# A change to a kernel

A Trainium2 kernel in raw Bass. Each change is traced through the code before it is run; then its result is given, and at the end why.

## The inputs

From the reference program:

~~~python
D_MODEL = 1024
BATCH = 1
SEQ = 2048
DEPTH = 1
MEM_LEN = 256
GLA_HEADS = 4
GLA_DK = D_MODEL // 16
GLA_DV = D_MODEL // 8
GLA_KW = GLA_HEADS * GLA_DK
GLA_WIDTH = GLA_HEADS * GLA_DV
GLA_GATE_RANK = 16
GLA_TAU = 16.0
GLA_CHUNK = 64
CONV_CH = D_MODEL // 4
CONV_WIDTH = 3
XA_HEADS = 4
XA_DH = D_MODEL // 16
XA_WIDTH = XA_HEADS * XA_DH
MIX_WIDTH = GLA_WIDTH + CONV_CH + XA_WIDTH
IN_SIZES = (GLA_KW, GLA_KW, GLA_WIDTH, GLA_WIDTH, GLA_GATE_RANK,
            CONV_CH, CONV_CH, CONV_CH, XA_WIDTH)
IN_COLS = sum(IN_SIZES)
D_FF = 4 * D_MODEL
LN_EPS = 1e-5
RMS_EPS = 1e-6
kernel_name = "hybrid_gla_shortconv_memxattn_deepnorm"
_drawn_inputs = setup_inputs
def setup_inputs(seed: int = 0) -> dict:
    key = jax.random.key(seed)
    ks = jax.random.split(key, 20)
    f32 = jnp.float32
    beta = (8.0 * DEPTH) ** -0.25
    def nrm(k, shape, scale):
        return jax.random.normal(k, shape, f32) * scale
    L = DEPTH
    return {
        "x": jax.random.normal(ks[0], (BATCH, SEQ, D_MODEL), f32),
        "mem": jax.random.normal(ks[1], (BATCH, MEM_LEN, D_MODEL), f32),
        "w_in": nrm(ks[2], (L, D_MODEL, IN_COLS), D_MODEL ** -0.5),
        "w_gate_up": nrm(ks[3], (L, GLA_GATE_RANK, GLA_KW), GLA_GATE_RANK ** -0.5),
        "b_gate": nrm(ks[4], (L, GLA_KW), 0.1),
        "conv_w": nrm(ks[5], (L, CONV_WIDTH, CONV_CH), CONV_WIDTH ** -0.5),
        "gla_norm_g": 1.0 + nrm(ks[6], (L, GLA_DV), 0.02),
        "w_mem_kv": nrm(ks[7], (L, D_MODEL, 2 * XA_WIDTH), D_MODEL ** -0.5),
        "w_out": nrm(ks[8], (L, MIX_WIDTH, D_MODEL), beta * MIX_WIDTH ** -0.5),
        "ln1_g": 1.0 + nrm(ks[9], (L, D_MODEL), 0.02),
        "ln1_b": nrm(ks[10], (L, D_MODEL), 0.02),
        "w_ff1": nrm(ks[11], (L, D_MODEL, D_FF), D_MODEL ** -0.5),
        "w_ff2": nrm(ks[12], (L, D_FF, D_MODEL), beta * D_FF ** -0.5),
        "ln2_g": 1.0 + nrm(ks[13], (L, D_MODEL), 0.02),
        "ln2_b": nrm(ks[14], (L, D_MODEL), 0.02),
    }
def setup_inputs(seed=0):
    import zlib
    import numpy as np
    out = dict(_drawn_inputs(seed))
    spreads = {}
    factors = {'b_gate': 6.1,
     'gla_norm_g': 22.899,
     'ln1_g': 2.734,
     'ln1_b': 2.766,
     'ln2_g': 7.522,
     'ln2_b': 7.883,
     'mem': 3.957,
     'w_mem_kv': 3.886}
    for name, (base, spread) in spreads.items():
        noise = np.random.default_rng([zlib.crc32(name.encode()), seed]).standard_normal(out[name].shape)
        drawn = base * np.exp(spread * noise) if base else spread * noise
        out[name] = __import__('jax').numpy.asarray(drawn.astype(out[name].dtype))
    for name, factor in factors.items():
        out[name] = (out[name] * factor).astype(out[name].dtype)
    return out
~~~

## The kernel

This version passes the check below. Parts that the changes do not touch are left out, as marked.

~~~python
from contextlib import ExitStack
import concourse.bass as bass
from concourse import mybir
F32 = mybir.dt.float32
F32R = mybir.dt.float32r
U8 = mybir.dt.uint8
ALU = mybir.AluOpType
ACT = mybir.ActivationFunctionType
AX_X = mybir.AxisListType.X
P = 128
BLK = 512
CH = 128
# ... lines 13 to 19 left out
RAW = 2
RING = 4
J_OUT_A, J_XQ, J_Q, J_OUT_B, J_K, J_C0, J_H0, J_V = 0, 4, 6, 8, 12, 14, 15, 16
# ... lines 23 to 42 left out
def hybrid_layer(nc, x, mem, w_in, w_gate_up, b_gate, conv_w, gla_norm_g, w_mem_kv, w_out,
                 ln1_g, ln1_b, w_ff1, w_ff2, ln2_g, ln2_b, normed, out):
    S, D = x.shape[1], x.shape[2]
    KT = D // P
    NBLK = S // BLK
# ... lines 48 to 51 left out
    assert (KT, NBLK, M, DFF) == (8, 4, 256, 4096)
    x_rows = x[0]
# ... lines 54 to 65 left out
    def slot_source(j):
        for half, j0 in ((0, J_OUT_A), (1, J_OUT_B)):
            if j0 <= j < j0 + 4:
                k = 2 * K_ORDER[j - j0]
                return wout_v[:, k:k + 2, 512 * half:512 * half + 512]
        if J_V <= j < J_V + 4:
            return win_v[:, 2 * (j - J_V):2 * (j - J_V) + 2, COL_V:COL_V + 512]
        return win_v[:, :, SLOT_COL[j]:SLOT_COL[j] + P]
    with ExitStack() as ctx:
        def sb(name, shape, dt=F32):
            return ctx.enter_context(nc.sbuf_tensor(name, shape, dt))
# ... lines 77 to 82 stand in the diff
        eps_ln = sb("eps_ln", [P, 1])
# ... lines 84 to 87 left out
        ff = Shared()
        ff.g1_col = sb("g1_col", [P, KT])
        ff.b1_col = sb("b1_col", [P, KT])
        ff.stats = sb("f_stats", [P, NT, 2, 6])
        ff.mvar = sb("f_mvar", [P, NT, 2])
        ff.rstd = sb("f_rstd", [P, NT])
        ff.nmean = sb("f_nmean", [P, NT])
        ones = sb("ones", [P, P])
        few = sb("few", [P, 28])
        with ExitStack() as at_x_piece:
            mk_low = at_x_piece.enter_context(nc.sbuf_tensor("mk_low", [P, 2, M], F32R))
        x_piece = sb("x_piece", [P, 1024])
        with ExitStack() as expand:
            def expand_sb(name, shape, dt=F32):
                return expand.enter_context(nc.sbuf_tensor(name, shape, dt))
# ... lines 103 to 112 left out
            with ExitStack() as late:
                ff.x_hi = late.enter_context(nc.sbuf_tensor("x_hi", [P, 4, 7, 512], F32R))
                ff.x_lo = late.enter_context(nc.sbuf_tensor("x_lo", [P, 4, 7, 512], F32R))
            with ExitStack() as early:
                early.enter_context(nc.sbuf_tensor("x_hi_first", [P, 3, 7, 512], F32R))
                x_ops2 = early.enter_context(nc.sbuf_tensor("x_ops2", [P, 2048], F32))
                early.enter_context(nc.sbuf_tensor("x_hi_rest", [P, 1536], F32))
                early.enter_context(nc.sbuf_tensor("x_lo_first", [P, 3, 7, 512], F32R))
                early.enter_context(nc.sbuf_tensor("x_lo_part", [P, 1560], F32))
                x_piece2 = early.enter_context(nc.sbuf_tensor("x_piece2", [P, 1024], F32))
# ... lines 123 to 125 left out
        with ExitStack() as contract:
            def contract_sb(name, shape, dt=F32):
                return contract.enter_context(nc.sbuf_tensor(name, shape, dt))
            contract_sb("expand_part", [P, 12288 + 3072])
            with ExitStack() as at_acc0:
                ff.held_hi = at_acc0.enter_context(nc.sbuf_tensor("held_hi", [P, 4, 1024], F32R))
                ff.held_lo = at_acc0.enter_context(nc.sbuf_tensor("held_lo", [P, 4, 1024], F32R))
# ... lines 133 to 137 left out
        rows = sb("rows", [P, 4, D])
# ... lines 139 to 158 left out
        with ExitStack() as at_gin:
            xq_low = at_gin.enter_context(nc.sbuf_tensor("xq_low", [P, 2, BLK], F32R))
        gin = sb("gin", [P, 2, BLK])
        with ExitStack() as at_y_raw:
            lowT = at_y_raw.enter_context(nc.sbuf_tensor("lowT", [6 * RANK, BLK], F32R))[:, :]
# ... lines 164 to 184 left out
        main_banks = ctx.enter_context(nc.psum_tensor("main", [P, RING, 512], F32))
        main = [main_banks[:, i, :] for i in range(RING)]
        sc_banks = ctx.enter_context(nc.psum_tensor("sc", [P, 2, 512], F32))
        sc = [sc_banks[:, i, :] for i in range(2)]
# ... lines 189 to 194 stand in the diff
        sc_done = [sem(f"sc_done{i}") for i in range(2)]
# ... lines 196 to 198 left out
        x_landed = [sem(f"x_landed{i}") for i in range(4)]
        res_landed = [sem(f"res_landed{i}") for i in range(4)]
# ... lines 201 to 207 stand in the diff
        low_hi_done, low_split, gate_hi = sem("low_hi_done"), sem("low_split"), sem("gate_hi")
# ... lines 209 to 216 left out
        ff.banks, ff.main_banks, ff.sc_banks = [sc[0], sc[1], ob, aux], main_banks, sc_banks
        ff.main, ff.xg_banks = main, [[sc[0], sc[1]], [ob, aux]]
        ff.col_landed = sem("col_landed")
        ff.x_blocks_landed, ff.x_turned = sem("x_blocks_landed"), sem("x_turned")
        ff.x_piece_landed = [sem(f"x_piece_landed{i}") for i in range(2)]
        ff.xg_done, ff.x_evac, ff.x_sum = sem("xg_done"), sem("x_evac"), sem("x_sum")
        ff.x_hi_done, ff.x_lo_done = sem("x_hi_done"), sem("x_lo_done")
        ff.w1_landed = [sem(f"w1_landed{i}") for i in range(4)]
        ff.w_sum, ff.slot_used = sem("w_sum"), sem("slot_used")
        ff.sem, ff.raw, ff.w_hi, ff.w_lo, ff.ident, ff.eps_ln = sem, raw, w_hi, w_lo, ident, eps_ln
# ... lines 227 to 238 stand in the diff
            eng.wait_ge(aux_done, AUX_USES * NBLK)
        def slot_n(t, j):
            if isinstance(t, int) and t == 0 and j < 8:
                return j
            return 28 * t - 4 + j
        def turn(t, j):
# ... lines 245 to 254 stand in the diff
            return (t, j + 4) if j + 4 < 28 else (t + 1, j + 4 - 28)
        def level_view(tile, s):
            return tile.rearrange("p (n w) -> p n w", w=2 * s)
        class Steps:
            def __init__(self, eng, semaphore, base):
                self.eng, self.semaphore, self.base, self.count = eng, semaphore, base, 0
# ... lines 261 to 263 left out
            def settle(self):
                self.eng.wait_ge(self.semaphore, self.base + self.count)
        @block.sync
        def _(sp):
            def load(t, j, source):
# ... lines 269 to 275 stand in the diff
            for m in range(2):
                sp.dma_start(mem_rows[m], mem[0, P * m:P * m + P, :]).then_inc(mem_landed[m], 16)
            def load_kv(i):
                src = wkv_v[:, :, P * i:P * i + P] if i < 2 else wkv_v[:, 4 * (i - 2):4 * (i - 2) + 4, 256:512]
# ... lines 280 to 286 stand in the diff
            load_kv(2)
# ... lines 288 to 290 left out
            load_first(3)
# ... lines 292 to 308 stand in the diff
            sp.dma_start(w1_block(ff.w_raw[2]), w1_source(w1_v, 0, 2)).then_inc(ff.w1_landed[2], 16)
        @block.gpsimd
        def _(pool):
# ... lines 312 to 319 left out
            for dst, src in ((low_raw, win_v[:, :, COL_LOW:COL_LOW + RANK]),
# ... lines 321 to 323 left out
                with nc.allow_non_contiguous_dma(reason="a few short rows, once"):
                    pool.dma_start(dst, src).then_inc(small_landed, 16)
            for c in range(2):
                with nc.allow_non_contiguous_dma(reason="a few short rows, once"):
# ... lines 328 to 346 left out
            def load_rows(t, j, landed):
                pool.nop(nofuse=True)
                pool.dma_start(rows[:, j, :], x_rows[bass.ds(BLK * t + P * j, P), :]).then_inc(landed[j], 16)
# ... lines 350 to 352 left out
            def store_normed(t, j):
# ... lines 354 to 367 stand in the diff
                    pool.wait_ge(stored[j], 16 * t)
# ... lines 369 to 373 left out
            for t in range(1, NBLK - 1):
                mixer_block(t, t + 1, x_landed)
# ... lines 376 to 385 left out
                pool.wait_ge(stored[j], 16 * NBLK)
# ... lines 387 to 392 stand in the diff
                    for k in range(4):
                        src = rows[:, j, P * (4 * b + k):P * (4 * b + k) + P]
                        ins = pe.transpose(sc[b][:, P * k:P * k + P], src, ident[:, :])
# ... lines 396 to 402 stand in the diff
                for k in (2 * q, 2 * q + 1):
                    ins = three(main[j % 4][:, :], hi[:, k, :], lo[:, k, :], xT_hi[:, k, :], xT_lo[:, k, :],
                                k == 0, k == KT - 1)
                if q == 3:
                    ins.then_inc(main_done, 1)
            def column_tile(t, j):
                for q in range(4):
                    column_quarter(t, j, q)
# ... lines 411 to 417 stand in the diff
                lo = w_lo[:, j % RING, :].rearrange("p (k n) -> p k n", k=2)
# ... lines 419 to 422 left out
                if i == 3:
                    ins.then_inc(main_done, 1)
                elif c == 3:
                    ins.then_inc(row_used, 1)
            def output_piece(t, j0, i, c):
                if j0 == J_OUT_A and c == 0:
# ... lines 429 to 438 left out
            def score(t, hp, c):
# ... lines 440 to 444 left out
                for l in range(7):
                    if l == 0:
                        k_side = kT[:, hp, tok]
                    elif l < 6:
# ... lines 449 to 507 left out
            def xattn_attend(t, j):
# ... lines 509 to 517 left out
                                            start=(m == 0), stop=(m == 1))
# ... lines 519 to 525 stand in the diff
                        if piece in X_BEFORE:
                            x_transposes(X_BEFORE.index(piece))
                        output_piece(t, J_OUT_A, piece // 4, piece % 4)
# ... lines 529 to 542 left out
                out_fill = [lambda i=i, c=c: output_piece(t, J_OUT_B, i, c) for i in range(4) for c in range(4)]
# ... lines 544 to 594 left out
                assert done == 32
            def mem_transposes(m, banks):
                pe.wait_ge(mem_landed[m], 16)
                for b, bank in enumerate(banks):
                    for k in range(4):
                        src = mem_rows[m][:, P * (4 * b + k):P * (4 * b + k) + P]
# ... lines 601 to 607 stand in the diff
                for k in range(KT):
                    hi = w_hi[:, i, P * k:P * k + P]
                    lo = w_lo[:, i, P * k:P * k + P]
                    ins = three(main[i][:, 0:M], hi, lo, y_hi[:, k, 0:M], y_lo[:, k, 0:M], k == 0, k == KT - 1)
                ins.then_inc(main_done, 1)
            def values(i, m):
                pe.wait_ge(lo_done, 3 + i)
                for k in range(4):
                    tok = slice(P * m, P * m + P)
                    ins = three(main[2 + m][:, 0:256], y_hi[:, 4 * i + k, tok], y_lo[:, 4 * i + k, tok],
                                w_hi[:, 2 + i, 256 * k:256 * k + 256], w_lo[:, 2 + i, 256 * k:256 * k + 256],
                                i == 0 and k == 0, i == 1 and k == 3)
                if i == 1:
                    ins.then_inc(main_done, 1)
# ... lines 622 to 648 left out
            for piece in range(32):
# ... lines 650 to 656 left out
                elif piece == X_PIECES[1]:
                    pe.wait_ge(ob_free, OB_USES * NBLK)
# ... lines 659 to 679 stand in the diff
                if slot_n(t, j) in (2, 3):
                    act.wait_ge(kv_landed[j - 2], 16)
                    act.activation(w_hi[:, j, :], kv_raw[j], ACT.Copy).then_inc(hi_done, 1)
                    return
                act.wait_ge(raw_landed[j % RAW], 16 * (raw_turn(t, j) + 1))
# ... lines 685 to 691 stand in the diff
                act.wait_ge(sc_done[b], uses + 1)
                act.activation(xT_hi[:, 4 * b:4 * b + 4, P * j:P * j + P],
                               sc[b][:, :].rearrange("p (k n) -> p k n", k=4), ACT.Copy).then_inc(xt_hi_done, 1)
            def gate_in(t, i):
                if i < 2 and isinstance(t, int) and t == 0:
# ... lines 697 to 703 left out
            def y_part(t, i):
                if i < 2:
                    if not (isinstance(t, int) and t == 0):
                        tile_done(t, J_OUT_B + 3)
# ... lines 708 to 777 left out
            def normalise(t, c, steps):
# ... lines 779 to 785 left out
                act.activation(rows[:, c, :], rows[:, c, :], ACT.Identity, scale=rstd[:, c:c + 1],
                               bias=nmean[:, c:c + 1]).then_inc(ln_out, 1)
            def mixer_block(t, with_out, steps):
                if with_out:
                    for j in range(4):
                        for b in range(2):
                            xT_part(8 * t + 4 + 2 * j + b, SC_USES * t + SC_FIRST + SC_XT + j, b, j)
                        if j > 0:
                            next_split(t, J_OUT_A + j - 1)
                    next_split(t, J_OUT_A + 3)
# ... lines 796 to 798 left out
                if not with_out:
                    split(0, J_Q)
                    split(0, J_Q + 1)
# ... lines 802 to 808 left out
                for j in range(4):
# ... lines 810 to 822 left out
                    elif with_out:
                        next_split(t, J_OUT_B + j - 1)
                    elif j >= 2:
# ... lines 826 to 833 left out
                if with_out:
                    next_split(t, J_OUT_B + 3)
# ... lines 836 to 904 left out
            def keys_copy(i):
                act.wait_ge(main_done, i + 1)
                act.activation(mkT[:, i, :], main[i][:, 0:M], ACT.Copy).then_inc(mk_hi_ready, 1)
            def values_copy(m):
                act.wait_ge(main_done, 3 + m)
# ... lines 910 to 914 left out
            split(0, 0)
            split(0, 1)
            x_part(0)
            split(0, 2)
            keys_copy(0)
            split(0, 3)
# ... lines 921 to 928 left out
            split(0, 4)
            split(0, 5)
# ... lines 931 to 935 left out
            assert steps.count == ACT_STEPS_FIRST, steps.count
            for t in range(1, NBLK):
                steps = Steps(act, act_step, ACT_STEPS_FIRST + ACT_STEPS * (t - 1))
                mixer_block(t, True, steps)
# ... lines 940 to 961 stand in the diff
            x_evacuate(act, ff, 5)
# ... lines 963 to 974 left out
            ff.normalise_row = lambda c: normalise(NBLK, c, steps)
# ... lines 976 to 987 stand in the diff
                dve.wait_ge(xt_hi_done, n + 1)
# ... lines 989 to 1035 left out
            def mask_scores(t, hp, c, steps):
                use = SC_USES * t + SC_FIRST + SC_GLA + 4 * hp + c + 1
                if isinstance(t, int) and t == 0 and hp == 0 and c == 0:
# ... lines 1039 to 1110 left out
            def output_tile(t, j0, half, c):
# ... lines 1112 to 1114 left out
                dst = rows[:, c, 512 * half:512 * half + 512]
# ... lines 1116 to 1151 left out
            def mixer_block(t, with_out, steps):
# ... lines 1153 to 1171 left out
                for j in range(4):
# ... lines 1173 to 1181 left out
                    if j == 3 and with_out:
                        output_tile(t, J_OUT_B, 1, 2)
                        output_tile(t, J_OUT_B, 1, 3)
# ... lines 1185 to 1189 left out
                    elif with_out:
                        next_split(t, J_OUT_B + j - 1)
                    elif j >= 2:
                        next_split(t, J_K + j - 2)
                if with_out:
                    next_split(t, J_OUT_B + 3)
# ... lines 1196 to 1202 left out
                if with_out:
                    next_split(t, J_K + 1)
                    statistics(t, J_OUT_B, 0, steps)
                    statistics(t, J_OUT_B, 1, steps)
# ... lines 1207 to 1210 left out
                if with_out:
                    statistics(t, J_OUT_B, 2, steps)
                    statistics(t, J_OUT_B, 3, steps)
# ... lines 1214 to 1285 left out
            split(0, 0)
            split(0, 1)
            x_part(0)
            split(0, 2)
            split(0, 3)
# ... lines 1291 to 1303 left out
            split(0, 4)
            split(0, 5)
# ... lines 1306 to 1308 left out
            assert steps.count == DVE_STEPS_FIRST, steps.count
            for t in range(1, NBLK):
                steps = Steps(dve, dve_step, DVE_STEPS_FIRST + DVE_STEPS * (t - 1))
# ... lines 1312 to 1322 stand in the diff
            x_sums(dve, ff, 2)
            x_low(dve, ff, 2, 0)
# ... lines 1325 to 1337 stand in the diff
            x_sums(dve, ff, 5)
# ... lines 1339 to 1361 left out
HALF_CHUNKS, CHUNKS, PRODUCTS = 8, 16, 7
EXPAND_SLOTS = PRODUCTS * CHUNKS
# ... lines 1364 to 1367 left out
KF = 16
CONTRACT_SLOTS = PRODUCTS * KF
# ... lines 1370 to 1380 left out
LAST_HELD = 2 * CONTRACT_SLOTS - TAIL_K
# ... lines 1382 to 1390 left out
def load_x_piece(eng, ff, normed, q, at):
    dst = ff.x_piece_of[at][:, :].rearrange("p (k a j n) -> p k a j n", k=2, a=2, j=2)
    quarter, kt = q % 2, q // 2 % 4
    for k in range(2):
        t0 = 512 * k + 256 * quarter
        for j in range(2):
            src = normed[t0:t0 + 256, 512 * j + P * kt:512 * j + P * kt + P].rearrange("(a p) n -> p a n", p=P)
            eng.dma_start(dst[:, k, :, j, :], src).then_inc(ff.x_piece_landed[at], 16)
def load_x_blocks(eng, ff, normed, q):
    quarter, kt = q % 2, q // 2 % 4
    for i, (j, k) in enumerate(((0, 1), (0, 0), (1, 0), (1, 1))):
        t0, c0 = 1024 + 512 * k + 256 * quarter, 512 * j + P * kt
        for g in range(4):
            dst = ff.x_piece_of[0][32 * g:32 * g + 32, 256 * i:256 * i + 256].rearrange("p (b n) -> p b n", n=32)
            src = normed[t0:t0 + 256, c0 + 32 * g:c0 + 32 * g + 32].rearrange("(b p) n -> p b n", p=32)
            eng.dma_start(dst, src).then_inc(ff.x_blocks_landed, 16)
# ... lines 1407 to 1470 left out
def slot_tile(ff, m):
    if m >= EXPAND_SLOTS:
        return ff.w_raw[(m - EXPAND_SLOTS) % 4]
    return (ff.w_raw[0], ff.s14[:, :], ff.s2[:, :], ff.s14[:, :], ff.w_raw[1], ff.w_raw[2], ff.w_raw[3])[m % PRODUCTS]
def slot_place(ff, m):
    s = m - EXPAND_SLOTS
    if LAST_HELD <= s < LAST_HELD + 4:
        return ff.held_hi[:, s - LAST_HELD, :], ff.held_lo[:, s - LAST_HELD, :]
    n = ff.first_slot + m
    return ff.w_hi[:, n % RING, :], ff.w_lo[:, n % RING, :]
def slot_high(act, ff, m):
    chunk, o = m // PRODUCTS, m % PRODUCTS
    s = m - EXPAND_SLOTS
    if m >= EXPAND_SLOTS:
        act.wait_ge(ff.fb_landed[s % 4], 32 * (s // 4 + 1))
    elif o in (0, 5, 6):
# ... lines 1487 to 1490 left out
    if m < 3:
        act.wait_ge(ff.row_used, ROWS_USED_B + m)
    elif m == 3:
        act.wait_ge(ff.main_done, ff.first_slot)
    elif s >= LAST_HELD + 4:
        act.wait_ge(ff.slot_used, m - 7)
    elif s >= LAST_HELD:
# ... lines 1498 to 1501 left out
    act.activation(hi, slot_tile(ff, m), ACT.Copy).then_inc(ff.hi_done, 1)
def slot_sum(dve, ff, m):
    chunk, o = m // PRODUCTS, m % PRODUCTS
# ... lines 1505 to 1510 left out
    elif o == 2:
        if chunk == 0:
            dve.wait_ge(ff.row_used, ROWS_USED_B + 1)
# ... lines 1514 to 1516 left out
    elif o == 3:
# ... lines 1518 to 1520 left out
    elif o == 4:
        dve.tensor_tensor(b21, b11, b21, ALU.subtract).then_inc(ff.w_sum, 1)
# ... lines 1523 to 1529 stand in the diff
def feed_forward(nc, block, ff, w1_v, w2_rows, normed, out_rows, ln1_g, ln1_b, ln2_g, ln2_b, HALF, NT):
    sem, acc = ff.sem, ff.acc
    w_hi, w_lo, eps_ln = ff.w_hi, ff.w_lo, ff.eps_ln
    g1_row, b1_row, g2_row, b2_row = ff.g1_row, ff.b1_row, ff.g2_row, ff.b2_row
    stats, mvar, rstd, nmean = ff.stats, ff.mvar, ff.rstd, ff.nmean
# ... lines 1535 to 1541 stand in the diff
    ff.xop_stored = sem("xop_stored")
    x_back = [sem(f"x_back{i}") for i in range(3)]
# ... lines 1544 to 1546 left out
    ff.fb_landed = [sem(f"fb_landed{i}") for i in range(4)]
# ... lines 1548 to 1550 left out
    ff.out_stored = out_stored = [sem(f"out_stored{c}") for c in range(NT)]
# ... lines 1552 to 1574 left out
    def place(hf, p):
        return PRODUCTS * hf + SEQUENCE[hf].index(p)
    def product_done(hf, p):
        return EXPAND_SLOTS + KF * (place(hf, p) + 1)
    @block.sync
    def _(sp):
        def store(chunk, p):
            dst = ff.h_dram[chunk // HALF_CHUNKS, p, 2 * (chunk % HALF_CHUNKS):2 * (chunk % HALF_CHUNKS) + 2, :, :]
            sp.dma_start(dst.rearrange("f p n -> p f n"), h_tile[p][:, :, :]).then_inc(h_stored[p], 16)
# ... lines 1584 to 1592 stand in the diff
            if p in (1, 2, 4, 6):
                t = {1: 0, 2: 1, 4: 2, 6: 3}[p]
                if hf == 0:
                    sp.wait_ge(t_stored[k % 2], 64 * (k // 2 + 1))
                src = ff.t_dram[t, k, :, :]
            else:
                j, d = {0: (0, 0), 3: (1, 1), 5: (1, 0)}[p]
                src = w2_rows[row + 256 * j:row + 256 * j + P, 512 * d:512 * d + 512]
            sp.dma_start(dst[:, 512:1024], src).then_inc(landed, 16)
        for chunk in range(CHUNKS):
            if chunk > 0:
                sp.wait_ge(h_ready, 4 * chunk)
                store(chunk - 1, 5)
# ... lines 1606 to 1616 stand in the diff
                    sp.wait_ge(h_stored[p], 16 * HALF_CHUNKS)
                for k in range(4):
                    load(0, 0, k)
            ahead = chunk == CHUNKS - 1
            if ahead:
                load(0, 0, 4)
            sp.wait_ge(h_ready, 4 * chunk + 2)
            store(chunk, 6)
            if ahead:
                load(0, 0, 5)
            sp.wait_ge(hs_ready, 4 * chunk + 1)
            store(chunk, 1)
            sp.wait_ge(h_ready, 4 * chunk + 3)
            store(chunk, 0)
            if ahead:
                load(0, 0, 6)
            sp.wait_ge(hs_ready, 4 * chunk + 2)
            store(chunk, 2)
            sp.wait_ge(hs_ready, 4 * chunk + 3)
            store(chunk, 4)
            if ahead:
                load(0, 0, 7)
        sp.wait_ge(h_ready, 4 * CHUNKS)
        store(CHUNKS - 1, 5)
        sp.wait_ge(hs_ready, 4 * CHUNKS)
        store(CHUNKS - 1, 3)
        for hf in range(2):
            if hf == 1:
                for p in range(PRODUCTS):
                    sp.wait_ge(h_stored[p], 16 * CHUNKS)
            for p in SEQUENCE[hf]:
                for k in range(KF):
                    if hf == 0 and p == 0 and k < 8:
                        continue
                    load(hf, p, k)
        for c in range(TAIL, NT):
            for d in range(2):
                cols = slice(512 * d, 512 * d + 512)
                sp.wait_ge(tail_ready, 2 * (c - TAIL) + d + 1)
                sp.dma_start(out_rows[HALF + P * c:HALF + P * c + P, cols], acc[1][:, c, cols]).then_inc(tail_stored, 16)
        sp.wait_ge(tail_stored, 32 * (NT - TAIL))
    @block.gpsimd
    def _(pool):
        pool.wait_ge(ff.xg_done, 2 * X_STEPS)
        load_x_blocks(pool, ff, normed, X_STEPS)
        for chunk in range(HALF_CHUNKS):
# ... lines 1663 to 1686 left out
        for k in range(KF):
# ... lines 1688 to 1691 left out
            if k + 2 < KF:
# ... lines 1693 to 1695 left out
        def load_acc(hf, c, slots):
            pool.wait_ge(slot_used, EXPAND_SLOTS + slots)
            pool.dma_start(acc[hf][:, c, :], normed[HALF * hf + P * c:HALF * hf + P * c + P, :]
                           ).then_inc(acc_landed[hf][c], 16)
        pool.wait_ge(slot_used, EXPAND_SLOTS + 1)
        load_row(g1_row, ln1_g)
        pool.wait_ge(slot_used, EXPAND_SLOTS + 4)
# ... lines 1703 to 1705 left out
        for c in range(NT):
            load_acc(1, c, 2 * KF + 2 * c)
# ... lines 1708 to 1719 left out
    def _(pe):
        three = three_products(pe)
        def expand(chunk):
            a, b = pairs[chunk % 2], pairs[1 - chunk % 2]
            for o in range(PRODUCTS):
# ... lines 1725 to 1731 stand in the diff
                    pe.wait_ge(ff.x_lo_done, 2 * X_STEPS)
# ... lines 1733 to 1736 left out
                elif o == 1 and chunk == 0:
                    pe.wait_ge(ff.main_free[0], FIRST // 4)
                    pe.wait_ge(ff.main_free[1], FIRST // 4)
                elif o == 1:
                    pe.wait_ge(z21_read, chunk)
                elif o in (2, 3, 4):
                    pe.wait_ge(snap_done, 3 * chunk + o - 1)
                elif o in (5, 6):
                    pe.wait_ge(z_done, 3 * chunk + o - 4)
                hi = w_hi[:, n % RING, :].rearrange("p (k n) -> p k n", k=4)
                lo = w_lo[:, n % RING, :].rearrange("p (k n) -> p k n", k=4)
# ... lines 1748 to 1754 left out
        def piece(hf, p, k, t):
            hi, lo = slot_place(ff, EXPAND_SLOTS + KF * place(hf, p) + k)
            bank = groups[p % 2][t]
            tok = slice(P * t, P * t + P)
            return three(bank[:, :], hi[:, tok], lo[:, tok], hi[:, 512:1024], lo[:, 512:1024],
                         p in STARTS and k == 0, k == KF - 1, onto=p not in STARTS)
        def contract(hf, p):
            if hf == 0 and p == 0:
                pe.wait_ge(z_done, 3 * CHUNKS)
            elif hf == 0 and p == 1:
                pe.wait_ge(z21_read, CHUNKS)
                pe.wait_ge(ff.main_free[2], FIRST // 4)
                pe.wait_ge(ff.main_free[3], FIRST // 4)
            else:
                pe.wait_ge(fo_free, 4 * (place(hf, p) - 1))
            for k in range(KF):
                if hf == 1 and p == 4 and k >= KF - BY_TILE:
# ... lines 1772 to 1778 stand in the diff
                    ins = piece(hf, p, k, t)
                ins.then_inc(slot_used, 1)
        for chunk in range(CHUNKS):
            expand(chunk)
        for hf in range(2):
            for p in SEQUENCE[hf]:
# ... lines 1785 to 1791 stand in the diff
                            if t == 3:
                                ins.then_inc(slot_used, 1)
                        if t < 3:
                            ins.then_inc(by_tile, 1)
# ... lines 1796 to 1802 stand in the diff
    def _(act):
        def snapshot(chunk, i, src):
            tile, kept = ((z11, h_stored[0]), (z22, h_stored[6]), (z12, h_stored[4]))[i]
            act.wait_ge(slot_used, PRODUCTS * chunk + i + 1)
# ... lines 1807 to 1815 left out
        def x_back_high(r):
            raw, hi, lo = back_tile(r)
            act.wait_ge(x_back[r % 3], 16 * (r // 3 + 1))
            act.wait_ge(slot_used, PRODUCTS * (HALF_CHUNKS - 1) + r // 2 + 1)
# ... lines 1820 to 1825 left out
        for chunk in range(CHUNKS):
            a, b = pairs[chunk % 2], pairs[1 - chunk % 2]
            m = PRODUCTS * chunk + 4
            last = chunk == HALF_CHUNKS - 1
            def back(k):
                if chunk == HALF_CHUNKS and k < BACK_LATE:
                    k += PRODUCTS - BACK_LATE
                elif not last or k >= PRODUCTS - BACK_LATE:
# ... lines 1834 to 1864 left out
            act.wait_ge(slot_used, PRODUCTS * chunk + 7)
# ... lines 1866 to 1875 left out
        for s in range(2 * CONTRACT_SLOTS):
            hf, at, k = s // CONTRACT_SLOTS, s // KF % PRODUCTS, s % KF
            if s + 4 < 2 * CONTRACT_SLOTS:
                slot_high(act, ff, EXPAND_SLOTS + s + 4)
# ... lines 1880 to 1886 left out
    def _(dve):
# ... lines 1888 to 1900 left out
        def completed(chunk, i, src, tile):
            dve.wait_ge(slot_used, PRODUCTS * chunk + 4 + i)
            dve.wait_ge(snap_done, 3 * chunk + 3)
            dve.tensor_tensor(tile[:, :, :], src[:, :, :], tile[:, :, :], ALU.add).then_inc(z_done, 1)
        def kept(chunk, p):
            if chunk > 0:
                dve.wait_ge(h_stored[p], 16 * chunk)
            elif p in (1, 3):
# ... lines 1909 to 1928 left out
        def add(hf, p, t):
            c, d, dst = acc_tile(hf, p, t)
            dve.wait_ge(init_done, 16 * hf + INIT_ORDER.index((c, d)) + 1)
            if p in SAME_TILE[hf]:
                dve.wait_ge(fo_free, 4 * place(hf, SAME_TILE[hf][p]) + t + 1)
            bank = groups[p % 2][t]
            dve.tensor_tensor(dst, dst, bank[:, :], ALU.add).then_inc(fo_free, 1)
        for chunk in range(CHUNKS):
# ... lines 1937 to 2082 left out
def kernel(**inputs):
# ... lines 2084 to 2094 left out
    B, S, D = inputs["x"].shape
# ... lines 2096 to 2100 left out
~~~

## The check

Each version is built for the chip and then run in the instruction-level simulator with its race detector on. The run must end, and the outputs must be finite and agree with the reference within bounds. A version can fail by a data race, a semaphore race, a deadlock, NaN or inf, wrong values, a read of memory that it has not written, or a refusal by the build. The simulator fills memory that was never written with NaN and refuses most reads of bytes that still belong to an earlier tile.

## Change 1, to the kernel above

~~~diff
--- before.py
+++ after.py
@@ -77,6 +77,8 @@
         def sem(name):
             return ctx.enter_context(nc.semaphore(name))
         raw = sb("raw", [P, RAW, 1024])
+        with ExitStack() as at_w:
+            w_bits = [at_w.enter_context(nc.sbuf_tensor(name, [P, RING, 1024], F32)) for name in ("w_hi_bits", "w_lo_bits")]
         w_hi = sb("w_hi", [P, RING, 1024], F32R)
         w_lo = sb("w_lo", [P, RING, 1024], F32R)
         ident = sb("ident", [P, P])
@@ -189,6 +191,8 @@
         ob = ctx.enter_context(nc.psum_tensor("ob", [P, 512], F32))
         aux = ctx.enter_context(nc.psum_tensor("aux", [P, 512], F32))
         raw_landed = [sem(f"raw_landed{i}") for i in range(RAW)]
+        saved = [sem(f"saved{i}") for i in range(RING)]
+        loaded = [sem(f"loaded{i}") for i in range(RING)]
         hi_done, lo_done, row_used = sem("hi_done"), sem("lo_done"), sem("row_used")
         main_done = sem("main_done")
         main_free = [sem(f"main_free{i}") for i in range(RING)]
@@ -201,7 +205,6 @@
         stored = [sem(f"stored{i}") for i in range(4)]
         mem_landed = [sem(f"mem_landed{i}") for i in range(2)]
         kv_landed = [sem(f"kv_landed{i}") for i in range(2)]
-        first_landed = [sem(f"first_landed{i}") for i in range(4)]
         mem_done, mem_free = sem("mem_done"), sem("mem_free")
         small_landed, const_done, const_step = sem("small_landed"), sem("const_done"), sem("const_step")
         xt_hi_done = sem("xt_hi_done")
@@ -227,12 +230,14 @@
         ff.hi_done, ff.lo_done, ff.row_used = hi_done, lo_done, row_used
         ff.main_free, ff.main_done, ff.stored = main_free, main_done, stored
         ff.first_slot = 28 * NBLK + 4
+        ff.first_split = 32
+        parts_dram = nc.dram_tensor("parts_dram", (28, 2, P, 1024), F32, kind="Internal").ap()
         ff.h_dram = nc.dram_tensor("h_dram", (2, 7, 16, P, 512), F32, kind="Internal").ap()
         ff.t_dram = nc.dram_tensor("t_dram", (4, 16, P, 512), F32, kind="Internal").ap()
         ff.xop_dram = nc.dram_tensor("xop_dram", (P, 4, 7, 512), F32, kind="Internal").ap()
         block = ctx.enter_context(nc.Block())
         def mixer_blocks_over(eng):
-            eng.wait_ge(lo_done, 28 * NBLK)
+            eng.wait_ge(lo_done, ff.first_split)
             eng.wait_ge(yhi_ready, 8 * NBLK)
             eng.wait_ge(y_ready, 8 * NBLK)
             eng.wait_ge(main_done, 28 * NBLK - 4)
@@ -245,10 +250,42 @@
             if isinstance(t, int) and t == 0 and j < 8:
                 return j // 4
             return 7 * t - 1 + j // 4
+        slots = [(0, j) for j in range(28) if not J_OUT_B <= j < J_OUT_B + 4]
+        slots += [(t, j) for t in range(1, NBLK) for j in range(28)] + [(NBLK, j) for j in range(8)]
+        split_n, saved_n, loaded_n = {}, {}, {}
+        stores, loads = [0] * RING, [0] * RING
+        for t, j in slots:
+            saved_n[t, j] = stores[j % RING]
+            if t == 0 or t == 1 and (j < 4 or J_OUT_B <= j < J_OUT_B + 4):
+                split_n[t, j] = len(split_n)
+                stores[j % RING] += 0 if t == 0 and j < 4 else 1
+            else:
+                loads[j % RING] += 1
+                loaded_n[t, j] = loads[j % RING]
+        assert len(split_n) == ff.first_split
         def raw_turn(t, j):
-            if isinstance(t, int) and t == 0 and j < 8:
+            if t == 0 and j < 8:
                 return j // RAW if j < RAW else j // RAW - 1
-            return (4 // RAW) * (7 * t - 1) + j // RAW - 1
+            return split_n[t, j] // RAW - 1
+        def weights_of(t, j):
+            return J_OUT_B + j - 4 if t == NBLK and j >= 4 else j
+        def reuse(eng, t, j):
+            if t == 0 and j < 16:
+                if 4 <= j < 8:
+                    eng.wait_ge(main_done, j - 3 if j < 6 else 4)
+                elif j >= 12:
+                    eng.wait_ge(main_done, slot_n(0, j - 8) + 1)
+                    eng.wait_ge(saved[j % RING], 32 * saved_n[t, j])
+                return
+            eng.wait_ge(saved[j % RING], 32 * saved_n[t, j])
+            p = j - 4
+            group = {0: 0, 8: 1, 16: 2}.get(p - p % 4)
+            if t == NBLK and p >= 4:
+                group = 1
+            if p < 0 or group is None or p % 4 == 3:
+                eng.wait_ge(main_done, slot_n(t, p) + 1)
+            else:
+                eng.wait_ge(row_used, 9 * t - 6 + 3 * group + p % 4 + 1)
         def following(t, j):
             if isinstance(t, int) and t == 0 and j < 8:
                 return 0, j + 8
@@ -269,7 +306,7 @@
                 if slot_n(t, j) in (4, 5):
                     sp.wait_ge(lo_done, slot_n(t, j) - 3)
                 else:
-                    sp.wait_ge(lo_done, slot_n(t, j) - RAW + 1)
+                    sp.wait_ge(lo_done, split_n[t, j] - RAW + 1)
                 shape = source.shape
                 dst = raw[:, j % RAW, :].rearrange("p (k n) -> p k n", k=shape[1])
                 sp.dma_start(dst, source).then_inc(raw_landed[j % RAW], 16)
@@ -280,7 +317,7 @@
                 sp.dma_start(kv_raw[i].rearrange("p (k n) -> p k n", k=src.shape[1]), src).then_inc(
                     raw_landed[i] if i < 2 else kv_landed[i - 2], 16)
             def load_first(j):
-                sp.dma_start(rows[:, j, :], x_rows[P * j:P * j + P, :]).then_inc(first_landed[j], 16)
+                sp.dma_start(rows[:, j, :], x_rows[P * j:P * j + P, :]).then_inc(x_landed[j], 16)
             load_kv(0)
             load_kv(1)
             load_first(0)
@@ -292,17 +329,24 @@
             for j in range(J_XQ, 28):
                 if not J_OUT_B <= j < J_OUT_B + 4:
                     load(0, j, slot_source(j))
+            def load_parts(t, j):
+                reuse(sp, t, j)
+                for i in range(2):
+                    sp.dma_start(w_bits[i][:, j % RING, :], parts_dram[weights_of(t, j), i, :, :]
+                                 ).then_inc(loaded[j % RING], 16)
             for t in range(1, NBLK):
                 for j in range(28):
-                    load(t, j, slot_source(j))
-            for i in range(4):
-                load(NBLK, i, slot_source(J_OUT_A + i))
-            for i in range(4):
-                load(NBLK, 4 + i, slot_source(J_OUT_B + i))
-            sp.wait_ge(lo_done, ff.first_slot - 1)
+                    if (t, j) in split_n:
+                        load(t, j, slot_source(j))
+                    else:
+                        load_parts(t, j)
+            for j in range(4):
+                load_parts(NBLK, j)
+            sp.wait_ge(lo_done, ff.first_split)
             sp.dma_start(w1_block(ff.w_raw[0]), w1_source(w1_v, 0, 0)).then_inc(ff.w1_landed[0], 16)
-            sp.wait_ge(lo_done, ff.first_slot)
             sp.dma_start(w1_block(ff.w_raw[1]), w1_source(w1_v, 0, 1)).then_inc(ff.w1_landed[1], 16)
+            for j in range(4, 8):
+                load_parts(NBLK, j)
             sp.wait_ge(row_used, ROWS_USED_B)
             sp.dma_start(w1_block(ff.w_raw[3]), w1_source(w1_v, 0, 3)).then_inc(ff.w1_landed[3], 16)
             sp.wait_ge(row_used, ROWS_USED_B + 1)
@@ -354,14 +398,27 @@
                 pool.wait_ge(ln_out, 4 * (t - 1) + j + 1)
                 pool.nop(nofuse=True)
                 pool.dma_start(normed[bass.ds(BLK * (t - 1) + P * j, P), :], rows[:, j, :]).then_inc(stored[j], 16)
-            pool.wait_ge(main_done, 14)
+            def store_parts(t, j):
+                pool.wait_ge(lo_done, split_n[t, j] + 1)
+                for i in range(2):
+                    pool.dma_start(parts_dram[weights_of(t, j), i, :, :], w_bits[i][:, j % RING, :]
+                                   ).then_inc(saved[j % RING], 16)
+            for j in (4, 5, 6, 7, 12, 13, 14, 15, 16, 17):
+                store_parts(0, j)
             for j in range(4):
                 transposed(0, j)
                 load_rows(1, j, x_landed)
+            for j in range(18, 28):
+                store_parts(0, j)
+            for j in range(4):
+                store_parts(1, J_OUT_A + j)
             def mixer_block(t, next_t, landed):
                 for j in range(4):
                     transposed(t, j)
                     load_rows(t - 1, j, res_landed)
+                if t == 1:
+                    for j in range(4):
+                        store_parts(1, J_OUT_B + j)
                 for j in range(4):
                     store_normed(t, j)
                 for j in range(4):
@@ -387,6 +444,11 @@
         @block.tensor
         def _(pe):
             three = three_products(pe)
+            def weights_ready(t, j):
+                if (t, j) in split_n:
+                    pe.wait_ge(lo_done, split_n[t, j] + 1)
+                else:
+                    pe.wait_ge(loaded[j % RING], 32 * loaded_n[t, j])
             def transposes(u_sc, j):
                 for b in range(2):
                     pe.wait_ge(sc_free[b], u_sc)
@@ -396,7 +458,7 @@
                     ins.then_inc(sc_done[b], 1)
             def column_quarter(t, j, q):
                 if q == 0:
-                    pe.wait_ge(lo_done, slot_n(t, j) + 1)
+                    weights_ready(t, j)
                     pe.wait_ge(main_free[j % 4], turn(t, j))
                 hi = w_hi[:, j % RING, :].rearrange("p (k n) -> p k n", k=KT)
                 lo = w_lo[:, j % RING, :].rearrange("p (k n) -> p k n", k=KT)
@@ -411,7 +473,7 @@
             def row_piece(t, j0, i, c, a_hi, a_lo, kt0):
                 j = j0 + i
                 if c == 0:
-                    pe.wait_ge(lo_done, slot_n(t, j) + 1)
+                    weights_ready(t, j)
                 if i == 0:
                     pe.wait_ge(main_free[c], turn(t, j0))
                 hi = w_hi[:, j % RING, :].rearrange("p (k n) -> p k n", k=2)
@@ -519,7 +581,7 @@
                 ins.then_inc(ob_done, 1)
             def mixer_block(t, with_out):
                 def x_transposes(j):
-                    pe.wait_ge(x_landed[j], 16 * t)
+                    pe.wait_ge(x_landed[j], 16 * (t + 1))
                     transposes(SC_USES * t + SC_FIRST + SC_XT + j, j)
                 if with_out:
                     for piece in range(16):
@@ -601,7 +663,7 @@
                         ins = pe.transpose(bank[:, P * k:P * k + P], src, ident[:, :])
                     ins.then_inc(sc_done[b] if m == 0 else mem_done, 1)
             def block_transposes(j):
-                pe.wait_ge(first_landed[j], 16)
+                pe.wait_ge(x_landed[j], 16)
                 transposes(SC_FIRST + SC_XT + j, j)
             def keys(i):
                 pe.wait_ge(lo_done, i + 1)
@@ -659,21 +721,6 @@
                     pe.wait_ge(aux_free, AUX_USES * NBLK)
                 if piece in X_PIECES:
                     x_transposes(pe, ff, X_PIECES.index(piece))
-        def reuse(eng, t, j):
-            if isinstance(t, int) and t == 0 and j < 16:
-                if 4 <= j < 8:
-                    eng.wait_ge(main_done, j - 3 if j < 6 else 4)
-                elif j >= 12:
-                    eng.wait_ge(main_done, slot_n(0, j - 8) + 1)
-                return
-            p = j - 4
-            group = {0: 0, 8: 1, 16: 2}.get(p - p % 4)
-            if isinstance(t, int) and t == NBLK and p >= 4:
-                group = 1
-            if p < 0 or group is None or p % 4 == 3:
-                eng.wait_ge(main_done, slot_n(t, p) + 1)
-            else:
-                eng.wait_ge(row_used, 9 * t - 6 + 3 * group + p % 4 + 1)
         @block.scalar
         def _(act):
             def split(t, j):
@@ -685,7 +732,8 @@
                 reuse(act, t, j)
                 act.activation(w_hi[:, j % RING, :], raw[:, j % RAW, :], ACT.Copy).then_inc(hi_done, 1)
             def next_split(t, j):
-                split(*following(t, j))
+                if following(t, j) in split_n:
+                    split(*following(t, j))
             def tile_done(t, j):
                 act.wait_ge(main_done, slot_n(t, j) + 1)
             def xT_part(n, uses, b, j):
@@ -940,22 +988,18 @@
                 assert steps.count == ACT_STEPS, steps.count
             steps = Steps(act, act_step, ACT_STEPS_FIRST + ACT_STEPS * (NBLK - 1))
             act.wait_ge(ff.col_landed, 32)
-            split(NBLK, 4)
             x_evacuate(act, ff, 0)
             x_high(act, ff, 0, 0)
             x_high(act, ff, 0, 1)
-            split(NBLK, 5)
             x_evacuate(act, ff, 1)
             x_high(act, ff, 1, 0)
             x_high(act, ff, 1, 1)
             x_evacuate(act, ff, 2)
-            split(NBLK, 6)
             x_high(act, ff, 2, 0)
             x_high(act, ff, 2, 1)
             x_evacuate(act, ff, 3)
             x_high(act, ff, 3, 0)
             x_high(act, ff, 3, 1)
-            split(NBLK, 7)
             x_evacuate(act, ff, 4)
             x_high(act, ff, 4, 0)
             x_high(act, ff, 4, 1)
@@ -976,12 +1020,13 @@
         @block.vector
         def _(dve):
             def split(t, j):
-                dve.wait_ge(hi_done, slot_n(t, j) + 1)
+                dve.wait_ge(hi_done, split_n[t, j] + 1)
                 src = kv_raw[j] if slot_n(t, j) in (2, 3) else raw[:, j % RAW, :]
                 dve.tensor_tensor(w_lo[:, j % RING, :], src, w_hi[:, j % RING, :].bitcast(F32),
                                   ALU.subtract).then_inc(lo_done, 1)
             def next_split(t, j):
-                split(*following(t, j))
+                if following(t, j) in split_n:
+                    split(*following(t, j))
             def tile_done(t, j):
                 dve.wait_ge(main_done, slot_n(t, j) + 1)
             def xT_part(n, b, j):
@@ -1312,11 +1357,9 @@
                 mixer_block(t, True, steps)
                 assert steps.count == DVE_STEPS, steps.count
             steps = Steps(dve, dve_step, DVE_STEPS_FIRST + DVE_STEPS * (NBLK - 1))
-            split(NBLK, 4)
             x_sums(dve, ff, 0)
             x_low(dve, ff, 0, 0)
             x_low(dve, ff, 0, 1)
-            split(NBLK, 5)
             x_sums(dve, ff, 1)
             x_low(dve, ff, 1, 0)
             x_low(dve, ff, 1, 1)
@@ -1325,13 +1368,11 @@
             x_low(dve, ff, 2, 1)
             output_tile(NBLK, 0, 0, 0)
             output_tile(NBLK, 0, 0, 1)
-            split(NBLK, 6)
             x_sums(dve, ff, 3)
             output_tile(NBLK, 0, 0, 2)
             output_tile(NBLK, 0, 0, 3)
             x_low(dve, ff, 3, 0)
             x_low(dve, ff, 3, 1)
-            split(NBLK, 7)
             x_sums(dve, ff, 4)
             x_low(dve, ff, 4, 0)
             x_low(dve, ff, 4, 1)
@@ -1523,7 +1564,7 @@
 def slot_low(dve, ff, m):
     s = m - EXPAND_SLOTS
     hi, lo = slot_place(ff, m)
-    dve.wait_ge(ff.hi_done, ff.first_slot + m + 1)
+    dve.wait_ge(ff.hi_done, ff.first_split + m + 1)
     if LAST_HELD <= s < LAST_HELD + 4:
         dve.wait_ge(ff.out_stored[4 + s - LAST_HELD], 16)
     dve.tensor_tensor(lo, slot_tile(ff, m), hi.bitcast(F32), ALU.subtract).then_inc(ff.lo_done, 1)
@@ -1535,7 +1576,7 @@
     z11, z22, z12, z21 = ff.z11, ff.z22, ff.z12, ff.z21
     h_s1, h_s2, h_s4 = ff.h_s1, ff.h_s2, ff.h_s4
     slot_used, lo_done, w_sum = ff.slot_used, ff.lo_done, ff.w_sum
-    FIRST = ff.first_slot
+    FIRST, SPLITS = ff.first_slot, ff.first_split
     snap_done, z_done, z21_read = sem("snap_done"), sem("z_done"), sem("z21_read")
     relu_step, h_ready, hs_ready = sem("relu_step"), sem("h_ready"), sem("hs_ready")
     h_stored = [sem(f"h_stored{i}") for i in range(PRODUCTS)]
@@ -1584,9 +1625,9 @@
         def load(hf, p, k):
             s = KF * place(hf, p) + k
             if s < 4:
-                sp.wait_ge(lo_done, FIRST + EXPAND_SLOTS - 2 + max(s - 1, 0))
+                sp.wait_ge(lo_done, SPLITS + EXPAND_SLOTS - 2 + max(s - 1, 0))
             else:
-                sp.wait_ge(lo_done, FIRST + EXPAND_SLOTS + s - 3)
+                sp.wait_ge(lo_done, SPLITS + EXPAND_SLOTS + s - 3)
             dst, landed = ff.w_raw[s % 4], ff.fb_landed[s % 4]
             sp.dma_start(dst[:, 0:512], ff.h_dram[hf, p, k, :, :]).then_inc(landed, 16)
             row = 512 * (k // 2) + P * (k % 2)
@@ -1606,11 +1647,11 @@
                 sp.wait_ge(hs_ready, 4 * chunk)
                 store(chunk - 1, 3)
             if chunk + 1 < CHUNKS:
-                sp.wait_ge(lo_done, FIRST + PRODUCTS * chunk + 5)
+                sp.wait_ge(lo_done, SPLITS + PRODUCTS * chunk + 5)
                 for b in range(2):
                     sp.dma_start(w1_block(ff.w_raw[b]), w1_source(w1_v, chunk + 1, b)).then_inc(ff.w1_landed[b], 16)
                 for b in range(2, 4):
-                    sp.wait_ge(lo_done, FIRST + PRODUCTS * chunk + 4 + b)
+                    sp.wait_ge(lo_done, SPLITS + PRODUCTS * chunk + 4 + b)
                     sp.dma_start(w1_block(ff.w_raw[b]), w1_source(w1_v, chunk + 1, b)).then_inc(ff.w1_landed[b], 16)
             else:
                 for p in range(PRODUCTS):
@@ -1725,7 +1766,7 @@
                 m = PRODUCTS * chunk + o
                 n = FIRST + m
                 on = b if o in (1, 3, 5) else a
-                pe.wait_ge(lo_done, n + 1)
+                pe.wait_ge(lo_done, SPLITS + m + 1)
                 if m == 0:
                     pe.wait_ge(ff.x_lo_done, 2 * X_STEPS - 1)
                 elif m == 1:
@@ -1772,7 +1813,7 @@
                     continue
                 if hf == 1 and p == 6 and k >= KF - TAIL_K:
                     continue
-                pe.wait_ge(lo_done, FIRST + EXPAND_SLOTS + KF * place(hf, p) + k + 1)
+                pe.wait_ge(lo_done, SPLITS + EXPAND_SLOTS + KF * place(hf, p) + k + 1)
                 for t in range(4):
                     if hf == 1 and p == 6 and k == 0:
                         pe.wait_ge(fo_free, 4 * place(hf, p) - 4 + t + 1)
@@ -1785,7 +1826,7 @@
                 contract(hf, p)
                 if hf == 1 and p == 4:
                     for k in range(KF - BY_TILE, KF):
-                        pe.wait_ge(lo_done, FIRST + EXPAND_SLOTS + KF * place(hf, p) + k + 1)
+                        pe.wait_ge(lo_done, SPLITS + EXPAND_SLOTS + KF * place(hf, p) + k + 1)
                     for t in range(4):
                         for k in range(KF - BY_TILE, KF):
                             ins = piece(hf, p, k, t)
@@ -1796,7 +1837,7 @@
         for t in range(4):
             for k in range(KF - TAIL_K, KF):
                 if t == 0:
-                    pe.wait_ge(lo_done, FIRST + EXPAND_SLOTS + CONTRACT_SLOTS + KF * 6 + k + 1)
+                    pe.wait_ge(lo_done, SPLITS + EXPAND_SLOTS + CONTRACT_SLOTS + KF * 6 + k + 1)
                 ins = piece(1, 6, k, t)
             ins.then_inc(fo_last, 1)
     @block.scalar
~~~

### Trace

1. The hunks in order.
- `w_bits`: two F32 `[P, RING, 1024]` tensors opened and closed before `w_hi` and `w_lo`.
- New `saved[4]` and `loaded[4]`. `first_landed[4]` goes.
- `ff.first_split = 32`, `parts_dram` (28, 2, P, 1024), and the `lo_done` wait of `mixer_blocks_over`.
- Tables `split_n`, `saved_n`, `loaded_n`; `raw_turn`, `weights_of`; `reuse` moves up and gains `saved`.
- SP: `load` counts by `split_n`, `load_first` increments `x_landed`, and `load_parts` replaces most loads; the w1 loads are reordered.
- Pool: `main_done` 14 goes, `store_parts` comes.
- PE: `weights_ready`, and `x_landed` waits become `16 * (t + 1)`.
- ACT and DVE: splits only for keys in `split_n`; the last four splits go.
- Feed-forward: `lo_done` and `hi_done` bases change from `FIRST` to `SPLITS`.

2. Do `w_bits` and `w_hi`/`w_lo` cover the same bytes? `at_w` closes before `w_hi` is opened, with the same order and sizes: 16 KiB each per partition. The same idiom is used by `at_acc0` and `at_gin`. Peak space does not grow. The DMA is F32 to F32, so no cast is asked on SP, and the stored bits were already written as F32R. DRAM grows by 28*2*128*1024*4 bytes, about 29 MB, small against 24 GiB.

3. Table values. At t=0, j=0..7 gives `split_n` 0..7 and j=12..27 gives 8..23, equal to `slot_n`. (1,0..3) gives 24..27 and (1,8..11) gives 28..31, total 32; the assertion holds. `following` yields (1,0..3) from (0,24..27) and (1,8..11) from (1,4..7); other successors of t>=1 are skipped on both ACT and DVE. The order is the same on SP, ACT and DVE.

4. Raw slots. (1,8): n=28, raw column 0, `raw_turn` = 13, so the wait is 16*14. Column 0 receives kv 0, then j=4,6 and n=8,10,...,28: 1+2+11 = 14 landings. SP reloads it after `lo_done` 27, meaning split 26, its previous reader, is over. It closes.

5. Stores, ring slot 0: (0,4), (0,12), (0,16), (0,20), (0,24), (1,0), (1,8), seven in all. `saved_n` is 0 at (0,4), 1 at (0,12), 5 at (1,0), 6 at (1,4) and (1,8), 7 from (1,12) on. Each store gives 2*16 = 32. Can a later store fill an earlier count? `store_parts(0,12)` waits for `lo_done` of that split, whose ACT write waited for `saved[0]` 32. The Trainium skill warns about two DMAs sharing a semaphore; here only the full 32 of a pair is awaited and no later pair is in flight.

6. Does the store read complete data, and is the source held? Pool waits `lo_done` >= `split_n + 1`; DVE's lo follows ACT's hi. The next writer, ACT or SP, waits `saved` in `reuse`. DVE overwrites `w_lo` only after `hi_done`, which follows that ACT wait. Closed by `eng.wait_ge(saved[j % RING], 32 * saved_n[t, j])`.

7. Is `parts_dram` written before it is read? Indices 4..7 and 12..27 come from t=0, 0..3 and 8..11 from t=1. `load_parts(1,4)` waits 192 on `saved[0]`; (0,4) was count 32. `load_parts(2,8)` and (4,4), both of weights 8, wait 224, which contains (1,8). The index and its ring slot agree modulo 4, so the awaited semaphore is the right one.

8. WAR against PE in `load_parts`. (1,4): p=0, `row_used` 9-6+1 = 4; V at t=0 gave 3, so 4 is OUT_A row 0. (1,7): p=3, `main_done` 28. (2,0): p=-4, `slot_n` 48, wait 49, the tile (1,24). (4,3): `main_done` 108. (4,4): `row_used` 31. (4,7): 112. Each is the previous occupant of the slot.

9. `loaded`: slot 0 gets (1,4) as 1, then (1,12) as 2; SP issues (1,12) only after PE finished (1,8), which follows (1,4), whose PE wait was 32. No mixed pairs in flight. ACT's write of (1,8) follows `main_done` of (1,4), which follows that landing.

10. Cycles at t=0. Split (0,21) needs the store of (0,17), in pool's first list. Split (0,22) needs the store of (0,18), after `transposed(0, j)` for four j. Those transposes feed xT, needed by the first column tile (0,4), so they precede it. Split (1,0) needs store (0,24), also before pool's block 1. No cycle is printed; pool's setup waits at 328 to 346 are left out.

11. Cycles at t=1. SP stands at `load_parts(1,7)` until OUT_A is over, then issues `load(1,8)`. ACT's split (1,8) already needs `main_done` of (1,4), later than OUT_A. `load_parts(1,12)` needs store (1,8), which pool issues after `transposed(1, j)` and residual loads, before `store_normed`. The x transposes lie among OUT_A pieces, so pool reaches the stores before K is wanted.

12. `x_landed`: SP gives 16, pool's `load_rows(1, ...)` the second 16. Can pool's increment satisfy `block_transposes`? Pool first passes `transposed(0, j)`, which by name and place follows the PE transposes that waited for the first 16; its body is left out. Later t=1 waits 32, t=2 waits 48, t=3 waits 64: matching one load per block.

13. Removed `pool.wait_ge(main_done, 14)`. It preceded the overwrite of `rows`; the rows' readers at t=0 are transposes, guarded by `transposed`. Pool now first sees `lo_done` 14, which implies `main_done` 10. At t=0 no printed tensor is used in those bytes besides `rows`, already filled by `load_first`.

14. `mixer_blocks_over`: formerly `lo_done` 112, through split (4,3), now 32. All raw reads end at 32. The wait also implied DVE progress to the end of block 3. `y_ready` 32, `yhi_ready` 32, `main_done` 108 and the aux wait remain and cover the block's products. Its callers and the intervening waits are left out.

15. Removed splits carried waits on `main_done`, `row_used` and `hi_done`. ACT's `xT_part` waits `sc_done`, and PE completes matmuls in program order, so older xT reads are over. DVE's counterpart waits `xt_hi_done`. The x stage has its own `x_evac`, `x_sum` and `x_hi_done`; those helper bodies are left out.

16. The end. SP loads w1 into `w_raw[0]`, `w_raw[1]` after `lo_done` 32; their definition is left out, but the old staggered 115 and 116 waits fit the two raw slots, whose last readers are now splits 30 and 31. `load_parts(4,4..7)` follows, then the row waits, which need those pieces. That order is acyclic.

17. Feed-forward counts: ACT's first slot makes `hi_done` 33, DVE waits 32+0+1, PE waits 33. SP's chunk wait is 32+7*chunk+5. `main_free` stays `FIRST // 4` = 29 as bank uses did not change. `first_slot + m` still picks the ring slot, and `main_done` 116 still counts all tiles.

18. Weighing. The riskiest new access is the SP write over `w_hi`/`w_lo`; it is closed by PE's `main_done`/`row_used` plus `saved` in `reuse`. What remains is possible ordering lost with lowered or removed waits, in lines left out. The printed counts all agree, so the forecast is a pass, with a data race the chief alternative.

Verdict before the run: it passes the check (chance of passing: 73 in 100).

### Result

The version read memory that it had not written, or went out of bounds.

~~~text
RuntimeError: Attempt to read data for sbuf tensor w_hi_bits (id: 7) accessed memory that's potentially conflicting with
  - w_hi (line 76, 
~~~

## Trying a fix

The message, cut after `w_hi (line 76,`, says a read of `w_hi_bits` met bytes belonging to `w_hi`; 7 is the former's id. Step 2 took shared addresses for sufficient, but the simulator also checks which tensor wrote the bytes. ACT's split writes `w_hi`, then `store_parts` reads those bytes through `w_bits[0]`, a separate tensor opened and closed in `at_w`. The new `w_bits` line set this off. The same slip covers `w_lo` against `w_lo_bits`, and, reversed, `load_parts` writes `w_bits` while PE reads `w_hi` and `w_lo`. A repair must give both sides one tensor, yet keep SP's DMA F32 to F32, since a cast during DMA needs GpSimd. The kernel's own `w_hi[:, j % RING, :].bitcast(F32)` does this for stores and loads alike.

~~~diff
--- before.py
+++ after.py
@@ -78,8 +78,7 @@
             return ctx.enter_context(nc.semaphore(name))
         raw = sb("raw", [P, RAW, 1024])
-        with ExitStack() as at_w:
-            w_bits = [at_w.enter_context(nc.sbuf_tensor(name, [P, RING, 1024], F32)) for name in ("w_hi_bits", "w_lo_bits")]
         w_hi = sb("w_hi", [P, RING, 1024], F32R)
         w_lo = sb("w_lo", [P, RING, 1024], F32R)
+        w_parts = [w_hi, w_lo]
         ident = sb("ident", [P, P])
         eps_ln = sb("eps_ln", [P, 1])
@@ -333,5 +332,5 @@
                 reuse(sp, t, j)
                 for i in range(2):
-                    sp.dma_start(w_bits[i][:, j % RING, :], parts_dram[weights_of(t, j), i, :, :]
+                    sp.dma_start(w_parts[i][:, j % RING, :].bitcast(F32), parts_dram[weights_of(t, j), i, :, :]
                                  ).then_inc(loaded[j % RING], 16)
             for t in range(1, NBLK):
@@ -402,5 +401,5 @@
                 pool.wait_ge(lo_done, split_n[t, j] + 1)
                 for i in range(2):
-                    pool.dma_start(parts_dram[weights_of(t, j), i, :, :], w_bits[i][:, j % RING, :]
+                    pool.dma_start(parts_dram[weights_of(t, j), i, :, :], w_parts[i][:, j % RING, :].bitcast(F32)
                                    ).then_inc(saved[j % RING], 16)
             for j in (4, 5, 6, 7, 12, 13, 14, 15, 16, 17):
~~~

Stores and loads now name the tensor that ACT and DVE write and PE reads, so no byte changes owner. Addresses, space and semaphore counts stay the same. The new risk is the build: a DMA now writes `w_hi` and `w_lo` as F32 while matmuls read them as F32R, and no printed line shows that accepted. A race hidden by the early stop, in left-out lines whose waits were lowered, is the second risk. Chance of passing: 62 in 100.

The patched version stopped with an error in the simulator.

~~~text
RuntimeError: Attempt to update semaphore #126 x_landed0 in software dma but it must start at 0 and instead its value is 16
~~~

### A second try, on top of the first

The refusal over `w_hi_bits` is gone, and the simulator got as far as the second fault. In the message, 126 is the number of `x_landed0` and 16 its value. A software DMA's semaphore must start at 0. The Trainium skill's DMA page likewise asks for a dedicated semaphore at 0 on first use. SP's changed `load_first(0)` raises `x_landed[0]` to 16; Pool's `load_rows(1, 0, x_landed)` then uses that semaphore for its first software DMA. Columns 1 to 3 have the same fault. SP's first loads need a semaphore that Pool never increments. `loaded[j]` belongs to SP alone and adds no semaphore: the first load counts 16, so weight waits become 32 per pair plus 16. `x_landed` returns to `16 * t`. `saved` comes from Pool only, `raw_landed` from SP only.

~~~diff
--- before.py
+++ after.py
@@ -317,5 +317,5 @@
                     raw_landed[i] if i < 2 else kv_landed[i - 2], 16)
             def load_first(j):
-                sp.dma_start(rows[:, j, :], x_rows[P * j:P * j + P, :]).then_inc(x_landed[j], 16)
+                sp.dma_start(rows[:, j, :], x_rows[P * j:P * j + P, :]).then_inc(loaded[j], 16)
             load_kv(0)
             load_kv(1)
@@ -448,5 +448,5 @@
                     pe.wait_ge(lo_done, split_n[t, j] + 1)
                 else:
-                    pe.wait_ge(loaded[j % RING], 32 * loaded_n[t, j])
+                    pe.wait_ge(loaded[j % RING], 32 * loaded_n[t, j] + 16)
             def transposes(u_sc, j):
                 for b in range(2):
@@ -581,5 +581,5 @@
             def mixer_block(t, with_out):
                 def x_transposes(j):
-                    pe.wait_ge(x_landed[j], 16 * (t + 1))
+                    pe.wait_ge(x_landed[j], 16 * t)
                     transposes(SC_USES * t + SC_FIRST + SC_XT + j, j)
                 if with_out:
@@ -663,5 +663,5 @@
                     ins.then_inc(sc_done[b] if m == 0 else mem_done, 1)
             def block_transposes(j):
-                pe.wait_ge(x_landed[j], 16)
+                pe.wait_ge(loaded[j], 16)
                 transposes(SC_FIRST + SC_XT + j, j)
             def keys(i):
~~~

Pool now makes the first increment of each `x_landed`. The first `load_parts` on each slot waits in `reuse` for block 1 tiles or pieces, which PE reaches only after `block_transposes` waited for 16, so no weight increment can fill that count. Waits of 48, 80 and on then count whole pairs. The run had stopped at an early row load, so later races, deadlocks or wrong values from the lowered waits remain possible. Chance of passing: 69 in 100.

The patched version passed the check.

The run confirms that the patched version passes; it was not run on a chip. The patch cures the second fault: SP increments `loaded[j]` and Pool `x_landed[j]`, so Pool's semaphore stands at 0 at its first DMA. The first try changed only the name through which the copies reach the bytes. Of the change, the overlaid `w_bits` and the use of `x_landed` for SP's loads are given up; the stored parts and the removal of `first_landed` stay. No run tested one hunk alone.

## Why change 1 failed

Two rules decide the case. The first comes from the stated check, as the first message bears out: most reads of bytes that still belong to one tensor are refused under another tensor's name. Before the change `w_hi` and `w_lo` were written and read under their own names. The first try leaves the offsets, dtype width and waits of the copies as change 1 set them, so by the printed code the refused read would find the right bytes on a chip, which was not run; for this fault the first try only quiets the check.

The second comes from the later message: a semaphore that a software DMA increments has to be at 0 when the first such DMA uses it. A count that fits every wait does not by itself meet this rule. Before the change `first_landed` took SP's loads, and `x_landed[j]` was untouched until Pool's `load_rows(1, j, x_landed)`. What a chip would do with the shared semaphore was not run.

The trace in hindsight. Step 2 went wrong. It did ask whether the pairs cover the same bytes, then closed on "The same idiom is used by `at_acc0` and `at_gin`". It took overlap for permission. The printed use of that idiom differs: `slot_place` returns `ff.held_hi` and `ff.held_lo`, and both the copy that writes and the product that reads go through it, under one name. Here the writer is `w_hi[:, j % RING, :]` in `split` and the reader is `w_bits[i][:, j % RING, :]` in `store_parts`. Those two lines, with the check's sentence on bytes of an earlier tile, showed the refusal before the run.

Step 12 saw that SP gives the first 16 of `x_landed` and Pool the second, but asked only whether the waits count correctly. It did not ask which kind of DMA each engine issues, nor what value Pool's first one finds.

Step 18 named the SP write as riskiest and passed over Pool's earlier read. Step 13's "first sees `lo_done` 14" is loose: Pool's first wait in the list is `lo_done` 5, for (0,4), and it reaches 14 at (0,17), which is still before `load_rows`. The counts in steps 3 to 5 and step 8 hold on a recount.

To carry over. When a change adds a second SBUF tensor over live bytes, check for each read that the last write used the same tensor name; a `bitcast` of the owning tensor keeps that name, a second allocation does not. When it merges two semaphores, check also that one which a software DMA increments is still at 0 when the first such DMA uses it, whatever else increments it.
